# A change to a kernel

A Trainium2 kernel in raw Bass. Each change is traced through the code before it is run; then its result is given, and at the end why.

## The inputs

From the reference program:

~~~python
D_MODEL = 2048
BATCH = 1
SEQ = 128
DEPTH = 2
DEC_BATCH = 1
DEC_SEQ = 256
PAST_LEN = 128
GRID_W = 64
HEAD_DIM = 128
A_Q_HEADS = 8
A_KV_HEADS = 2
B_HEADS = 8
A_WIDTH = A_Q_HEADS * HEAD_DIM
A_KV_WIDTH = A_KV_HEADS * HEAD_DIM
B_WIDTH = B_HEADS * HEAD_DIM
L0_WIDTH = A_WIDTH + B_WIDTH
L0_IN = A_WIDTH + 2 * A_KV_WIDTH + 3 * B_WIDTH + L0_WIDTH
NA_WIN_H = 8
NA_WIN_W = 16
MLA_HEADS = 16
Q_LORA = 512
KV_LORA = 512
QK_NOPE = 128
QK_ROPE = 64
V_DIM = 128
L1_WIDTH = MLA_HEADS * V_DIM
L1_IN = Q_LORA + KV_LORA + QK_ROPE + L1_WIDTH
Q_BLOCK = 128
ROPE_THETA = 10000.0
EPS = 1e-6
NEG_INF = -1e30
kernel_name = 'hybrid_diffusion_prefix_step'
_drawn_inputs = setup_inputs
def setup_inputs(seed: int = 0) -> dict:
    key = jax.random.key(seed)
    ks = jax.random.split(key, 28)
    f32 = jnp.float32
    def nrm(k, shape, scale=1.0):
        return jax.random.normal(k, shape, f32) * scale
    def gain(k, n):
        return 1.0 + 0.05 * jax.random.normal(k, (n,), f32)
    D = D_MODEL
    return {
        'x_prompt': nrm(ks[0], (BATCH, SEQ, D)),
        'x_sample': nrm(ks[1], (DEC_BATCH, DEC_SEQ, D)),
        'cache_l0_a_k': nrm(ks[2], (DEC_BATCH, PAST_LEN, A_KV_HEADS, HEAD_DIM)),
        'cache_l0_a_v': nrm(ks[3], (DEC_BATCH, PAST_LEN, A_KV_HEADS, HEAD_DIM)),
        'cache_l0_b_k': nrm(ks[4], (DEC_BATCH, PAST_LEN, B_HEADS, HEAD_DIM)),
        'cache_l0_b_v': nrm(ks[5], (DEC_BATCH, PAST_LEN, B_HEADS, HEAD_DIM)),
        'cache_l1_ckv': nrm(ks[6], (DEC_BATCH, PAST_LEN, KV_LORA)),
        'cache_l1_krope': nrm(ks[7], (DEC_BATCH, PAST_LEN, QK_ROPE)),
        'c': nrm(ks[8], (DEC_BATCH, D)),
        'c_ctx': nrm(ks[9], (D,)),
        'l0_norm': gain(ks[10], D),
        'l0_ada_w': nrm(ks[11], (D, 3 * D), 0.5 * D ** -0.5),
        'l0_ada_b': nrm(ks[12], (3 * D,), 0.02),
        'l0_w_in': nrm(ks[13], (D, L0_IN), D ** -0.5),
        'l0_q_norm': gain(ks[14], HEAD_DIM),
        'l0_k_norm': gain(ks[15], HEAD_DIM),
        'l0_rpb': nrm(ks[16], (B_HEADS, 2 * NA_WIN_H - 1, 2 * NA_WIN_W - 1), 0.2),
        'l0_w_out': nrm(ks[17], (L0_WIDTH, D), L0_WIDTH ** -0.5),
        'l1_norm': gain(ks[18], D),
        'l1_ada_w': nrm(ks[19], (D, 3 * D), 0.5 * D ** -0.5),
        'l1_ada_b': nrm(ks[20], (3 * D,), 0.02),
        'l1_w_in': nrm(ks[21], (D, L1_IN), D ** -0.5),
        'l1_q_a_norm': gain(ks[22], Q_LORA),
        'l1_w_q_b': nrm(ks[23], (Q_LORA, MLA_HEADS * (QK_NOPE + QK_ROPE)), Q_LORA ** -0.5),
        'l1_kv_a_norm': gain(ks[24], KV_LORA),
        'l1_w_kv_b': nrm(ks[25], (KV_LORA, MLA_HEADS * (QK_NOPE + V_DIM)), KV_LORA ** -0.5),
        'l1_w_out': nrm(ks[26], (L1_WIDTH, D), L1_WIDTH ** -0.5),
        'final_norm': gain(ks[27], D),
    }
def setup_inputs(seed=0):
    import zlib
    import numpy as np
    out = dict(_drawn_inputs(seed))
    spreads = {}
    factors = {'cache_l0_a_k': 8.0,
     'cache_l0_a_v': 8.0,
     'cache_l0_b_k': 38.88,
     'cache_l0_b_v': 32.144,
     'cache_l1_ckv': 5.829,
     'cache_l1_krope': 8.0,
     'l0_q_norm': 8.0,
     'l0_rpb': 64.0,
     'l1_q_a_norm': 8.0,
     'l1_w_q_b': 2.676}
    for name, (base, spread) in spreads.items():
        noise = np.random.default_rng([zlib.crc32(name.encode()), seed]).standard_normal(out[name].shape)
        drawn = base * np.exp(spread * noise) if base else spread * noise
        out[name] = __import__('jax').numpy.asarray(drawn.astype(out[name].dtype))
    for name, factor in factors.items():
        out[name] = (out[name] * factor).astype(out[name].dtype)
    return out
~~~

## The kernel

This version passes the check below. Parts that the changes do not touch are left out, as marked.

~~~python
from contextlib import ExitStack
import numpy as np
import concourse.bass as bass
from concourse import mybir
F32 = mybir.dt.float32
F32R = mybir.dt.float32r
ALU = mybir.AluOpType
ACT = mybir.ActivationFunctionType
X = mybir.AxisListType.X
P = 128
D = 2048
KT = D // P
CH = 512
NT = 3
# ... lines 15 to 17 left out
GRID_W = 64
# ... lines 19 to 24 left out
SLOT = 1024
SPC = KT * CH // SLOT
KPS = SLOT // CH
RAW_RING, HI_RING, ADA_RING = 6, 3, 7
ADA_PAIRS = 5
# ... lines 30 to 36 stand in the diff
SC0 = HEAD ** -0.5
SC1 = (HEAD + ROPE) ** -0.5
GROUP = 4
LATENT = TOK - P
UNITS = GROUP * NT
# ... lines 42 to 44 left out
N_A, N_B, N_OUT, N_GATE, N_H = 2, 2, D // CH, D // CH, 4
EARLY = 12
LAST = 3
Y_CUT = D // 2
W_KV = 0
W_QA = W_KV + SPC
W_A = W_QA + SPC
W_B = W_A + N_A * 2 * SPC
W_O0 = W_B + (N_B * 4 - 1) * SPC
# ... lines 54 to 96 left out
RES_0, ROWS_0 = 1, 1
# ... lines 98 to 108 left out
def need(eng, sem, count):
    if count > 0:
        eng.wait_ge(sem, count)
# ... lines 112 to 118 left out
        self.before = Pair(index - 1) if index > 0 else None
# ... lines 120 to 131 left out
def build(nc, t_in, t_out):
    ctx = ExitStack()
    with ctx:
# ... lines 135 to 192 left out
        rows = sb("rows", [P, 6, CH])
# ... lines 194 to 226 left out
        gathered = sb("gathered", [P, 8])
        column = sb("column", [P, 33])
# ... lines 229 to 237 stand in the diff
        ada_flat = ada.rearrange("p r n -> p (r n)")
        ada_pair = [ada_flat[:, 2 * q * SLOT:2 * (q + 1) * SLOT] for q in range(3)]
# ... lines 240 to 247 left out
        AD = bank("ada_bank")
        S = [bank("scores0"), bank("scores1")]
        TB = bank("turned")
        OB = bank("attended")
        BX = [S[0], S[1], TB, OB]
        PAIR_BANKS = G + [AD]
        QB = [S[0], S[1], OB]
# ... lines 255 to 263 left out
        v_in = [sem(f"v_in{i}") for i in range(V_RING)]; v_used = sem("v_used")
        gv_in = [sem(f"gv_in{i}") for i in range(V_RING)]; gv_used = sem("gv_used")
        column_set = sem("column_set"); summed = sem("summed")
        rows_free = sem("rows_free")
# ... lines 268 to 271 left out
        evac = sem("evac")
# ... lines 273 to 281 left out
        gate_done = sem("gate_done")
# ... lines 283 to 292 left out
        o_made = sem("o_made"); o_gated = sem("o_gated"); o_hi = sem("o_hi"); o_low = sem("o_low")
        grow_out = sem("grow_out"); gbc_in = sem("gbc_in"); res_in = sem("res_in")
        res_done = sem("res_done"); x1_out = sem("x1_out"); x1_last = [sem(f"x1_last{t}") for t in range(NT)]; y_left = sem("y_left"); y_right = sem("y_right"); gained = sem("gained")
        y_out = sem("y_out"); fn_in = sem("fn_in"); lc_in = sem("lc_in"); gain_in = sem("gain_in")
        x1_dram = nc.dram_tensor("x1_scratch", [P, NT, D], F32, kind="Internal").ap()
# ... lines 298 to 316 stand in the diff
        sums_at += [W_O0 + j for j in sorted(sums_in_out)]
        V_END = len(SUMS) * KT
# ... lines 319 to 336 left out
        def stack(head):
            if head < 2 * N_H:
# ... lines 339 to 353 left out
        def _(sp):
# ... lines 355 to 369 left out
            for e in range(1, SLICES):
                for half in range(2):
                    load_w(2 * e - 2 + half)
                    for q in range(2):
                        load_ada(SPC // 2 * e + 2 * half + q)
            load_w(W_A - 2)
            load_w(W_A - 1)
# ... lines 377 to 382 left out
            def load_spare():
                for n, place in enumerate(spare):
                    sp.dma_start(place, t_in["ada_all"][3 * HALVES + n]
# ... lines 386 to 393 stand in the diff
                at = 3 * HALVES + 2 * (KT - V_GATE + v % V_GATE) + v // V_GATE
                sp.dma_start(gate_ring[:, v % V_RING, :], t_in["ada_all"][at]).then_inc(gv_in[v % V_RING], 16)
            for w in range(W_A, W_A + 2):
                load_w(w)
            sp.wait_ge(ada_used, 2 * HALVES)
            in_order = list(visits)
            load_visit(visits[in_order[0]])
            for v in range(V_RING):
                load_sum(v)
            for w in range(W_A + 2, W_END):
                load_w(w)
                slot = w - RAW_RING
                if slot in in_order[:-1]:
                    load_visit(visits[in_order[in_order.index(slot) + 1]])
                for v in range(V_RING, V_END):
                    if sums_at[v - V_RING] == slot:
                        load_sum(v)
                if slot == W_O0 + 2 * SPC:
                    sp.wait_ge(o_done, N_UH)
                    load_spare()
                if slot == W_QL + LAST:
# ... lines 415 to 419 left out
            for t in range(NT):
# ... lines 421 to 425 left out
                sp.dma_start(out[:, Y_CUT:D], u[:, t, Y_CUT:D]).then_inc(y_out, 16)
            sp.wait_ge(y_out, 96)
        @block.tensor
        def _(pe):
# ... lines 430 to 512 left out
            def ada_visit(slot):
                if slot not in visits:
                    return
                q = visits[slot]
                if q == 0:
                    need(pe, rows_free, ROWS_0)
                    need(pe, slice_copied, SLICES)
                for i in range(VISIT):
                    k, half = 2 * q + i // 2, i % 2
                    p = VISIT * q + i
                    landed(pe, p_in, p)
                    for gg in range(2):
# ... lines 525 to 536 stand in the diff
                if k == SHARED - 1:
                    last.then_inc(spare_used, 1)
            def add_partitions(bank_, half, sums):
                for gg in range(2):
                    g = 2 * half + gg
                    for v in range(2):
# ... lines 543 to 555 stand in the diff
                pe.wait_ge(x_free, X_QN)
                for half in range(2):
                    last = add_partitions(S[0], half, [[gate_acc[:, half, v, gg * CH:(gg + 1) * CH]
                                                        for gg in range(2)] for v in range(2)])
                last.then_inc(summed, 1)
            def ada_slice(e, visits):
                for v in visits:
                    if v == 0:
                        need(pe, slice_copied, e)
                    for half in range(2):
                        at = SPC * e + 2 * v + half
                        landed(pe, ada_in, at // 2)
                        slot = ada_pair[at // 2 % ADA_PAIRS][:, at % 2 * SLOT:(at % 2 + 1) * SLOT]
                        for kk in range(KPS):
                            k = 4 * v + 2 * half + kk
                            g = k % 4
                            last = pe.matmul(AD[32 * g:32 * g + 32, :], silu_c[:, k, :],
                                             slot[:, kk * CH:(kk + 1) * CH],
                                             start=(v == 0), stop=(v == 3), tile_position=(0, 32 * g))
                        last.then_inc(ada_used, 1)
            def gather_slice(e):
                need(pe, slice_copied, e + 1)
                need(pe, t_free, T_M + e)
                turn(TB, [rows[:, e % 2, b * P:(b + 1) * P] for b in range(4)]).then_inc(t_done, 1)
            def turn_tokens(k):
                if k >= len(QB):
                    before = k - len(QB)
# ... lines 583 to 608 left out
            def gate_slot(i, j):
# ... lines 610 to 612 left out
                for b in range(GROUP):
                    if j == 0:
                        pe.wait_ge(evac, M_G + i * GROUP + b - 3)
# ... lines 616 to 675 left out
            def first_chunks(e, c, tiles=range(NT)):
                if e == 0 and c == 1:
                    for half in range(2):
                        pe.wait_ge(x0_free[half], KT // 2)
# ... lines 680 to 695 left out
            for i in range(N_A):
# ... lines 697 to 717 left out
                for n in range(UNITS):
                    prob_turn(n0 + n, n % NT, tau + (1 + GROUP + n))
                    if n + 2 < UNITS:
# ... lines 721 to 725 left out
                    for piece in (2 * n, 2 * n + 1):
                        j = piece // NT
                        chunk_slot((W_A + SPC + j + i * (2 * SPC)), j, m + NT, tiles=[piece % NT])
                    for j in beside(n):
                        ada_visit(W_A + SPC + j + i * (2 * SPC))
                attend_a(UNITS - 1)
            for i in range(N_B):
                w0, m = W_B + i * 4 * SPC, (M_B + i * 4 * NT)
                tau, n0 = (T_B + i * T_B_PER), (N_UB + i * UNITS)
                for j in range(3 * SPC):
                    if j == 3 * SPC - 1:
                        need(pe, t_free, tau + 2 * GROUP)
                        if i == N_B - 1:
                            pe.wait_ge(x_free, X_U0 + EARLY)
# ... lines 740 to 747 stand in the diff
                        need(pe, evac, m)
                        turn_in(tau + h, token_blocks(stage[0], h * P))
                    if SPC + 1 <= j < SPC + 5:
                        h = j - SPC - 1
                        need(pe, evac, m + NT)
# ... lines 753 to 755 left out
                    if i == N_B - 1 and early_u0(j):
# ... lines 757 to 765 left out
                for n in range(UNITS):
                    prob_turn(n0 + n, n % NT, tau + (2 * GROUP + n))
                    if n + 2 < UNITS:
# ... lines 769 to 771 left out
                    if i == N_B - 1:
# ... lines 773 to 777 left out
                attend_b(UNITS - 1)
            finish_turned_chunk(X_U0, W_O0, M_O0, UNITS // NT, N_UH, T_H)
            for i in range(N_OUT - 1):
# ... lines 781 to 789 stand in the diff
            first_latent_chunk()
# ... lines 791 to 797 stand in the diff
                if k > 0:
                    pe.matmul(*low, start=False, stop=False)
                last = pe.matmul(AD[:, 0:TOK], kr_pair[:, k].rearrange("p s n -> p (s n)"), act_hi[:, k, :],
# ... lines 801 to 804 left out
            for i in range(N_GATE - 1):
                for j in range(SPC):
                    gate_slot(i, j)
                    if i == 0 and j == 0:
                        pe.wait_ge(evac, M_KR + 1)
# ... lines 810 to 816 stand in the diff
            for j in range(SPC):
                gate_slot(N_GATE - 1, j)
# ... lines 819 to 825 left out
            def rope_chunk(c):
# ... lines 827 to 829 left out
                for j in range(R_SLOTS):
# ... lines 831 to 833 left out
                    for t in range(NT):
                        if j == 0:
                            pe.wait_ge(evac, m + t + 1 - 4)
                        rows_t = slice(t * P, (t + 1) * P)
# ... lines 838 to 846 left out
            def turn_rope(index):
                c = index // 4
                pe.wait_ge(evac, M_R + (c + 1) * NT)
# ... lines 850 to 853 left out
            def pair_product(g, c):
# ... lines 855 to 860 left out
                pe.wait_ge(evac, g.m + c + 1 - 4)
# ... lines 862 to 929 left out
            def pair_attention(g, following):
                for t in range(NT):
# ... lines 932 to 940 left out
                    if following is None:
                        if t == 0:
                            pe.wait_ge(pair_low, PAIR_PRODUCTS * 2 * N_H - 1)
# ... lines 944 to 955 left out
                    if following is None:
                        if t == 0:
                            pe.wait_ge(pair_low, PAIR_PRODUCTS * 2 * N_H)
# ... lines 959 to 983 left out
        def _(act):
# ... lines 985 to 1019 left out
            def evacuate(m, w, outs, scale=1.0, banks=G):
                for t, out in enumerate(outs):
                    tile_done(m, w, t)
                    copy(out, banks[t][:], scale).then_inc(evac, 1)
            def evacuate_gate(m, w, col, tiles=range(NT), banks=G):
                for t in tiles:
                    tile_done(m, w, t)
                    copy(u[:, t, col:col + CH], banks[t][:], 0.5)
                    act.activation(stage[1][:, t, :], banks[t][:], ACT.Tanh, scale=0.5).then_inc(evac, 1)
# ... lines 1029 to 1047 left out
            def square_sums(rows_, sizes, at, width, before):
                for t, tile in enumerate(sizes):
                    if before + t > 0:
                        act.wait_ge(ss_ready, before + t)
# ... lines 1052 to 1061 left out
            def copy_slice(e):
                act.wait_ge(ada_used, SPC * (e + 1))
                need(act, t_done, T_M + e - 1)
                copy(rows[:, e % 2, :], AD[:]).then_inc(slice_copied, 1)
# ... lines 1066 to 1090 left out
            act.wait_ge(evac, NT)
# ... lines 1092 to 1095 left out
            for i in range(N_A):
                m, tau, n0 = (M_A + i * (2 * NT)), (T_A + i * T_A_PER), (N_UA + i * UNITS)
                for j in range(SPC):
# ... lines 1099 to 1106 left out
                    if j == 1:
# ... lines 1108 to 1111 left out
                        copy(k_group, v4[:, :, slice(i * HEAD, i * HEAD + HEAD)]).then_inc(group_copied, 1)
# ... lines 1113 to 1139 left out
            for i in range(N_B):
                m, tau = (M_B + i * 4 * NT), (T_B + i * T_B_PER)
                n0 = (N_UB + i * UNITS)
                for j in range(3 * SPC):
# ... lines 1144 to 1161 left out
                    if i == N_B - 1:
                        for k in early_u0(j):
                            turned_high(X_U0 + k, act_hi[:, k, :], TOK)
# ... lines 1165 to 1171 stand in the diff
                        evacuate_gate(m + (2 * NT), w_gate, i * CH + N_A * CH, [0, 1])
                    prob_copy(n0 + n, n % NT, tau + (2 * GROUP + n))
                    if n + 2 < UNITS:
                        exponent(n0 + (n + 2), (n + 2) % NT, NEAR)
                    if n == 0:
                        evacuate_gate(m + (2 * NT), w_gate, i * CH + N_A * CH, [2])
                    for j in beside(n) if i < N_B - 1 else []:
# ... lines 1179 to 1182 left out
                    if i == N_B - 1 and n % NT == 1:
                        split_hi(W_O0 + 2 + n // NT)
            def chunk_squares(i, res, sums, tiles=range(NT)):
                cols = slice(i * CH, i * CH + CH)
                for t in tiles:
                    need(act, res_done, res + t + 1)
                    need(act, ss_ready, sums + t)
                    act.activation(prob[:, 0:2, :].rearrange("p a n -> p (a n)")[:, 0:CH], u[:, t, cols],
                                   ACT.Square, accum_out=ss[:, slice(i * NT + t, i * NT + t + 1)])\
# ... lines 1192 to 1218 left out
            act.wait_ge(v_used, V_END)
# ... lines 1220 to 1237 left out
            for c in range(2):
                for j in range(4 if c == 0 else 0, SPC):
                    if j == SPC - 1 and c == 0:
                        evacuate(M_QL, (W_QL + j), [stage[0][:, t, :] for t in range(NT)])
                    if j == SPC - 1 and c == 1:
                        act.wait_ge(vb_out, N_B * 16)
                        evacuate((M_QL + NT), (W_QL + SPC + j), [v4[:, kt, :] for kt in KEY_TILE])
                    split_hi(W_QL + c * SPC + j + 2)
            for t in range(NT):
                act.wait_ge(evac, M_QL + 1 + t)
# ... lines 1248 to 1250 left out
            copy(krot, AD[:, 0:TOK]).then_inc(evac, 1)
            split_hi(W_G + 1)
            for t in range(NT):
                act.wait_ge(evac, M_QL + NT + 1 + t)
                act.wait_ge(ss_ready, SS_LAT - 2 * NT + 1 + t)
                act.activation(stage[1][:, t, :], v4[:, KEY_TILE[t], :], ACT.Square,
                               accum_out=ss[:, NT + t:NT + t + 1]).then_inc(ss_ready, 1)
            for i in range(N_GATE):
# ... lines 1259 to 1265 stand in the diff
                            turned_high(X_CKV + j - 4, ckv_hi[:, j - 4, :], KEYS)
                    split_hi(W_G + i * SPC + j + 2)
                act.wait_ge(gate_done, (N_A + N_B) * NT + i * GROUP)
# ... lines 1269 to 1271 left out
                for b in range(GROUP):
# ... lines 1273 to 1279 left out
                    act.activation(gate_tanh[:, b, :], PAIR_BANKS[b][:, 0:TOK], ACT.Tanh, scale=0.5)\
                        .then_inc(evac, 1)
            turned_high(X_KR, kr_hi[:], KEYS)
            act.wait_ge(gate_done, (N_A + N_B) * NT + N_GATE * GROUP)
# ... lines 1284 to 1290 left out
            def rope_high(index):
                act.wait_ge(x_done, X_R + (index if index < 6 else 7) + 1)
                for h in range(2):
                    high, _, half = stack_halves(index, h)
                    copy(high, bank_of(X_R + index)[half, 0:TOK]).then_inc(rope_hi, 1)
            def pair_out(g, c):
# ... lines 1297 to 1303 left out
                if c < 2:
                    copy(qT[:, h + c, 0:P], bank_[:, 0:P], SC1)
                    copy(q_hi[:, h + c, P:TOK], bank_[:, P:TOK], SC1).then_inc(evac, 1)
                elif c < 4:
                    copy(kT[:, h + c - 2, 0:P], bank_[:, 0:P])
                    copy(k_hi[:, h + c - 2, P:KEYS], bank_[:, P:KEYS]).then_inc(evac, 1)
                elif c == 4:
                    copy(v4[:, 0, h * P:(h + 2) * P], bank_[:, 0:2 * P])
                    copy(v_hi[:, 1, h * P:(h + 2) * P], bank_[:, 2 * P:4 * P]).then_inc(evac, 1)
                else:
                    copy(v_hi[:, 2:4, h * P:(h + 2) * P],
                         bank_[:].rearrange("p (t d) -> p t d", t=2)).then_inc(evac, 1)
# ... lines 1316 to 1326 left out
            def turned_p_high(g, n):
                if n < 4:
                    need(act, o_made, 4 * (g.index - 1) + 3 + n % 2)
                if g.index == N_H and n == 2:
                    act.wait_ge(o_low, 2 * N_H)
# ... lines 1332 to 1337 left out
            def pair_attention(g, following):
                for t in range(NT):
# ... lines 1340 to 1346 left out
                    after, m = (g, n + 2) if t < NT - 1 else (following, 0)
# ... lines 1348 to 1378 left out
            def scale_left(t):
                act.wait_ge(rstd_ready, POW_Y + t + 1)
                act.wait_ge(gained, (N_OUT - 1) * NT)
                part = u[:, t, 0:Y_CUT]
                copy(part, part, rstd[:, t:t + 1]).then_inc(y_left, 1)
# ... lines 1384 to 1394 left out
        def _(dve):
# ... lines 1396 to 1434 left out
            def modulation(first, third, gain):
                for which in range(2):
                    x = first + which
                    dve.wait_ge(x_done, x + 1)
                    for v in range(2):
                        part = BX[x % 4][:].rearrange("p (j g q) -> p q g j", j=4, g=4)[:, v]
# ... lines 1441 to 1453 left out
            def modulation_slice(e):
                need(dve, t_done, T_M + e + 1)
                at = slice(KPS * e, KPS * (e + 1))
# ... lines 1457 to 1466 left out
            def add_rows(third_at, used, count):
                dve.wait_ge(used, count)
                dve.wait_ge(rows_in, 8 * 16)
                rows_at = rows[:, third_at, :]
                dve.tensor_tensor(rows_at, AD[:], rows_at, ALU.add).then_inc(rows_free, 1)
            def add_sums(third_at, part, bank_, count):
# ... lines 1473 to 1480 stand in the diff
                    return dve.tensor_scalar(out, slot, scalar, None, ALU.mult)
# ... lines 1482 to 1498 stand in the diff
                half, k = at // V_GATE, at % V_GATE
                landed(dve, gv_in, at)
                need(dve, gv_used, at)
                for v in range(2):
                    acc = gate_acc[:, half, v, :]
                    last = add_product(acc, gate_ring[:, at % V_RING, :], KT - V_GATE + k, v,
# ... lines 1505 to 1517 left out
            def token_sum(t, squares):
# ... lines 1519 to 1522 left out
                dve.tensor_scalar(ms[:, t:t + 1], total, 1.0 / D, EPS, ALU.mult, ALU.add).then_inc(ms_ready, 1)
            def last_residual(t, m, w_end):
# ... lines 1525 to 1528 left out
                dve.tensor_tensor(stage[0][:, t, :], G[t][:], gate_bc[:, min(t, 1), D - CH:D], ALU.mult)\
                    .then_inc(evac, 1)
                dve.wait_ge(evac, m + t + 1)
# ... lines 1532 to 1592 left out
            def finish_gate(m, gates, col, tiles=range(NT)):
                for t in tiles:
                    need(dve, evac, m + t + 1)
                    at = u[:, t, col:col + CH]
                    dve.scalar_tensor_tensor(out=at, in0=stage[1][:, t, :], scalar=1.0, in1=at,
                                             op0=ALU.add, op1=ALU.mult).then_inc(gate_done, 1)
                need(dve, gate_done, gates + tiles[-1] + 1)
            def finish_turned_gate(i):
                for b in range(GROUP):
                    at = gated[:, i * GROUP + b, :]
                    dve.wait_ge(evac, M_G + i * GROUP + b + 1)
                    dve.scalar_tensor_tensor(out=at, in0=gate_tanh[:, b, :], scalar=1.0, in1=at,
                                             op0=ALU.add, op1=ALU.mult).then_inc(gate_done, 1)
                dve.wait_ge(gate_done, (N_A + N_B) * NT + (i + 1) * GROUP)
# ... lines 1607 to 1612 left out
            def finish_turned_chunk(x, xh, w, first):
                split_lo(w + first + 2)
                for k in range(EARLY, KT):
# ... lines 1616 to 1621 stand in the diff
                own.add(dve.tensor_scalar(gain_q[:], gain_q[:], SC0, None, ALU.mult))
                for t in range(NT):
# ... lines 1624 to 1681 left out
            for half in range(2):
                dve.wait_ge(x0_free[half], KT // 2)
# ... lines 1684 to 1694 left out
            for i in range(N_A):
                m, tau, n0 = (M_A + i * (2 * NT)), (T_A + i * T_A_PER), (N_UA + i * UNITS)
                for j in range(SPC):
# ... lines 1698 to 1733 left out
                    if j in sums_in_a:
                        for v in range(2):
                            part_product(i * SPC + sums_in_a[j], v)
                for n in range(UNITS):
                    if n + 2 < UNITS:
# ... lines 1739 to 1743 left out
                    for j in beside(n):
                        split_lo(W_A + SPC + j + 2 + i * (2 * SPC))
                    part_product(i * SPC + 2 + n // 2, n % 2)
                output(n0 + (UNITS - 1), NT - 1, i * CH + (GROUP - 1) * P)
                if i == 0:
                    add_rows(2, p_used, P_END)
            for i in range(N_B):
                m, tau = (M_B + i * 4 * NT), (T_B + i * T_B_PER)
                n0, col = (N_UB + i * UNITS), (N_A + i) * CH
                if i == 0:
                    dve.wait_ge(o_done, n0)
# ... lines 1755 to 1762 stand in the diff
                        maximum(n0 + 1, 1, 0, True)
                    split_lo(W_B + i * 4 * SPC + j + 2)
                    if j in sums_in_b[i]:
                        for v in range(2):
                            part_product(sums_in_b[i][j], v)
                    if i == N_B - 1:
                        for k in early_u0(j):
                            low_block(X_U0, XH_U0, k)
                for n in range(UNITS):
                    if n + 2 < UNITS:
                        maximum(n0 + (n + 2), (n + 2) % NT, (n + 2) // NT, True)
                    if 1 <= n <= NT:
                        finish_gate(m + (2 * NT), ((N_A + i) * NT), col, [n - 1])
                    if n > 0:
                        output(n0 + (n - 1), (n - 1) % NT, col + (n - 1) // NT * P)
                    for j in beside(n) if i < N_B - 1 else []:
                        split_lo(W_B + (i * 4 + 3) * SPC + j + 2)
                    if i == 0 and n in sums_in_units:
                        part_product(sums_in_units[n], n % 2)
                    if i == N_B - 1 and n % NT == 2:
# ... lines 1783 to 1789 stand in the diff
            dve.wait_ge(res_in, 32)
            residual(0)
            for i in range(1, N_OUT - 1):
                for j in range(SPC):
                    split_lo(W_O0 + i * SPC + j + 2)
                    if SPC * i + j in sums_in_out:
                        for v in range(2):
                            part_product(sums_in_out[SPC * i + j], v)
                dve.wait_ge(evac, M_O0 + (i + 1) * NT)
                dve.wait_ge(res_in, 32 * (i + 1))
                residual(i * CH)
# ... lines 1801 to 1807 stand in the diff
            def trunk_sum(t):
                token_sum(t, SS_OUT0 + (N_OUT - 1) * NT)
# ... lines 1810 to 1814 left out
            first, rest = slice(0, D - CH), slice(D - CH, D)
# ... lines 1816 to 1889 left out
            for i in range(N_GATE - 1):
                for j in range(3 if i == 0 else 0, SPC):
# ... lines 1892 to 1898 stand in the diff
                if j < 4:
                    turned_low(X_QN + j, qn_hi[:, j, :], qn_lo[:, j, :], TOK, XH_QN + j)
# ... lines 1901 to 1905 left out
            def rope_low(index):
                for h in range(2):
                    high, low, half = stack_halves(index, h)
                    dve.wait_ge(rope_hi, 2 * index + h + 1)
                    last = dve.tensor_tensor(low, bank_of(X_R + index)[half, 0:TOK], high.bitcast(F32),
                                             ALU.subtract)
                last.then_inc(x_free, 1)
            for c in range(2):
                split_lo(W_R + c * R_SLOTS + 2)
                for t in range(1, NT):
                    dve.wait_ge(evac, M_R + c * NT + t + 1)
# ... lines 1917 to 1924 left out
            def pair_lower(g, c):
                at, bank_ = 2 * g.parity + c % 2, pair_bank(g.index, c)
                dve.wait_ge(evac, g.m + c + 1)
# ... lines 1928 to 1942 left out
            def scale(g, n):
                at = g.n + n
                part = prob[:, at % 3, 0:P if n < 2 else 3 * P]
# ... lines 1946 to 1948 left out
                dve.tensor_scalar(part, part, rinv[:, at % 4:at % 4 + 1], None, ALU.mult).then_inc(p_scaled, 1)
# ... lines 1950 to 1963 left out
            def out_low(g, h):
                head = 2 * g.index + h
                dve.wait_ge(o_hi, head + 1)
                dve.tensor_tensor(act_lo[:, head, :], gated[:, head, :], act_hi[:, head, :].bitcast(F32),
                                  ALU.subtract).then_inc(o_low, 1)
            def pair_attention(g, following):
                for t in range(NT):
# ... lines 1971 to 1991 left out
                    after, m = (g, n + 2) if t < NT - 1 else (following, 0)
# ... lines 1993 to 2030 left out
            dve.wait_ge(evac, M_O1 + NT)
# ... lines 2032 to 2054 left out
            def scale_middle(t):
                dve.wait_ge(rstd_ready, POW_Y + t + 1)
                part = u[:, t, Y_CUT:D - CH]
                dve.tensor_scalar(part, part, rstd[:, t:t + 1], None, ALU.mult).then_inc(y_right, 1)
            def scale_last(t):
                part = u[:, t, D - CH:D]
                dve.scalar_tensor_tensor(out=part, in0=part, scalar=rstd[:, t:t + 1], in1=fnorm[:, D - CH:D],
                                         op0=ALU.mult, op1=ALU.mult).then_inc(y_right, 1)
            for i in range(1, N_OUT - 1):
# ... lines 2064 to 2068 left out
                dve.wait_ge(evac, M_O1 + (i + 1) * NT)
# ... lines 2070 to 2092 left out
        def _(pool):
            def power(at, width):
                need(pool, ms_ready, at + 1)
                part = slice(0, width)
                pool.tensor_tensor(rstd[:, part], ms[:, part], mhalf[:, part], ALU.pow).then_inc(rstd_ready, 1)
# ... lines 2098 to 2105 left out
            pool.memset(rows[:, 2:6, :], 0.0).then_inc(rows_zero, 1)
# ... lines 2107 to 2127 left out
            for g in range(4):
# ... lines 2129 to 2131 left out
                pool.dma_start(rows[group, 3:6, :], bass.AP(b1.tensor, b1.offset + g * CH,
                                                            [[0, 2], [D, 3], [1, CH]])).then_inc(rows_in, 16)
# ... lines 2134 to 2141 left out
            for i in range(N_B):
                m, n0 = (M_B + i * 4 * NT), (N_UB + i * UNITS)
# ... lines 2144 to 2149 left out
                pool.dma_start(kcache[:], kc[:, slice(i * CH, i * CH + CH)]).then_inc(kc_in, 16)
                pool.dma_start(v4[:, 1, :], vc[:, slice(i * CH, i * CH + CH)]).then_inc(vc_in, 16)
# ... lines 2152 to 2156 left out
                    .then_inc(bias_ready, 1)
                need(pool, evac, m + NT)
# ... lines 2159 to 2166 stand in the diff
                pool.wait_ge(grow_out, 32 * (layer + 1))
# ... lines 2168 to 2174 stand in the diff
                pool.dma_start(stage[1][:, 0, :], t_in["x_prompt"][0][:, cols]).then_inc(res_in, 16)
                pool.dma_start(stage[1][:, 1:3, :],
# ... lines 2177 to 2187 left out
            pool.wait_ge(vb_out, N_B * 16)
            pool.dma_start(v4[:, 1, :], t_in["cache_l1_ckv"][0]).then_inc(lc_in, 16)
            pool.dma_start(krows[:, 1, 0, :], t_in["cache_l1_krope"][0]).then_inc(lc_in, 16)
            power(POW_LAT, 2 * NT)
# ... lines 2192 to 2198 stand in the diff
                pool.dma_start(stage[1], x1_dram[:, :, slice(i * CH, i * CH + CH)]).then_inc(res_in, 16)
            for t in range(NT):
                token_power(POW_Y, t)
            pool.wait_ge(side_out, 64)
            pool.wait_ge(kb_out, N_B * 16)
            pool.wait_ge(vb_out, N_B * 16)
# ... lines 2205 to 2208 left out
SS_OUT0 = (1 + 1 + N_A) * NT
SS_LAT = SS_OUT0 + N_OUT * NT + 2 * NT
def token_order():
    column, row = np.meshgrid(np.arange(GRID_W), np.arange(4), indexing="ij")
    token = row * GRID_W + column
    return np.concatenate([token[GRID_W // 2 - 1::-1].reshape(-1), token[GRID_W // 2:].reshape(-1)])
def slots(w, columns):
    out = []
    for c in columns:
        part = w[:, c:c + CH].reshape(KT // KPS, KPS, P, CH)
        out.append(part.transpose(0, 2, 1, 3).reshape(KT // KPS, P, SLOT))
    return out
def lay_out(x):
# ... lines 2222 to 2248 left out
    rows = np.stack([f["l0_ada_w"], f["l1_ada_w"]]).reshape(2, KT, P, 3, 2, SLOT)\
# ... lines 2250 to 2302 left out
~~~

## The check

Each version is built for the chip and then run in the instruction-level simulator with its race detector on. The run must end, and the outputs must be finite and agree with the reference within bounds. A version can fail by a data race, a semaphore race, a deadlock, NaN or inf, wrong values, a read of memory that it has not written, or a refusal by the build. The simulator fills memory that was never written with NaN and refuses most reads of bytes that still belong to an earlier tile.

## Change 1, to the kernel above

~~~diff
--- before.py
+++ after.py
@@ -30,7 +30,8 @@
 V_RING, P_RING = 3, 4
 SHARED = 2
 V_GATE = KT - SHARED
-SUMS = [(4, 0), (4, 1), (3, 0), (3, 1)]
+SUMS = [(4, 0), None, (4, 1), (3, 0), (3, 1)]
+VISITED = KT // 2
 SLICES = KT // KPS
 HALVES = 2 * KT
 EPS = 1e-6
@@ -229,9 +230,10 @@
         late_acc = sb("late_acc", [P, 2, CH], F32, at=late_at)
         bias_acc = sb("bias_acc", [P, 2, 2, CH], F32, at=bias_at)
         halves = ada.rearrange("p r (g n) -> p r g n", g=2)
-        early_of = [[rows[:, 0:2, :], u[:, 0:2, D - CH:D]], [halves[:, 0], halves[:, 1]],
-                    [halves[:, 2], halves[:, 3]], [halves[:, 2], halves[:, 3]]]
-        sums_of = early_of[:2] + [[rows[:, 0:2, :], late_acc[:]], [bias_acc[:, 0], bias_acc[:, 1]]]
+        gate_of = [[halves[:, 0], halves[:, 1]], [halves[:, 2], halves[:, 3]]]
+        scale_of = [[rows[:, 0:2, :], u[:, 0:2, D - CH:D]], [halves[:, 0], halves[:, 1]]]
+        early_shift = [halves[:, 2], halves[:, 3]]
+        shift_of = [[rows[:, 0:2, :], late_acc[:]], [bias_acc[:, 0], bias_acc[:, 1]]]
         spare_k = sb("spare_k", [P, 2, 2, CH], F32, at=kT_at)
         spare_q = sb("spare_q", [P, 2, CH], F32, at=qT_at)
         spare = [spare_k[:, 0], spare_k[:, 1], spare_q[:], v4[:, 2:4, :]]
@@ -298,19 +300,16 @@
         gate_dram = nc.dram_tensor("gate_scratch", [2, 2, D], F32, kind="Internal").ap()
         block = ctx.enter_context(nc.Block())
         VISIT = 4
-        visits = {W_A + 2 * q + 1: q for q in range(SPC)}
-        P_END = 2 * KT
+        visits = {W_A + 2 * q + 1: q for q in range(VISITED // 2)}
+        P_END = 2 * VISITED
         sums_in_a = {5: 0, 6: 1}
-        sums_in_b = [{j: KT + n for n, j in enumerate(j for j in range(2, 23) if j % 4 != 1)},
-                     {j: 2 * KT + 4 + n
-                      for n, j in enumerate((2, 3, 4, 5, 6, 7, 8, 9, 11, 13, 15, 16, 18, 19, 20, 22))}]
-        sums_in_units = {n: 2 * KT + (n - 2) // 2 for n in range(2, 10)}
-        sums_in_out = {SPC * i + j: 3 * KT + 4 + 6 * (i - 1) + n
-                       for i, places in ((1, (0, 1, 2, 4, 5, 6)), (2, (0, 1, 2, 4, 5)))
-                       for n, j in enumerate(places)}
-        sums_in_out = {at: v + 1 for at, v in sums_in_out.items()}
-        sums_in_out[UNITS // NT] = 3 * KT + 4
-        V_MOVED = [None, None, 3 * KT - 2, 3 * KT + 4]
+        sums_in_b = [{j: KT + n for n, j in enumerate(j for j in range(23) if j != 16)},
+                     {j: 2 * KT + 10 + n for n, j in enumerate(j for j in range(23) if j != 20)}]
+        sums_in_units = {n: 2 * KT + 6 + (n - 2) // 2 for n in range(2, 10)}
+        out_places = [SPC * i + j for i, places in ((0, range(UNITS // NT, SPC)), (1, (0, 1, 2, 4, 5, 6)),
+                                                    (2, (0, 1, 2, 4, 5, 6))) for j in places]
+        sums_in_out = {at: 4 * KT + n for n, at in enumerate(out_places)}
+        V_MOVED = 4 * KT - 2
         sums_at = [W_A + i * 2 * SPC + j for i in range(N_A) for j in (5, 6, 8, 9, 11, 12, 13, 15)]
         sums_at += [W_B + j for j in sums_in_b[0]] + [W_B + 3 * SPC + j for j in (2, 3, 5, 6)]
         sums_at += [W_B + 4 * SPC + j for j in sums_in_b[1]]
@@ -386,8 +385,12 @@
                                  .rearrange("p (g n) -> p g n", g=2)).then_inc(spare_in, 16)
             def load_sum(v):
                 need(sp, v_used, v + 1 - V_RING)
-                third, half = SUMS[v // KT]
-                at = (third - 2) * HALVES + 2 * (v % KT) + half
+                if SUMS[v // KT] is None:
+                    half, k = divmod(v % KT, KT - VISITED)
+                    at = 2 * (VISITED + k) + half
+                else:
+                    third, half = SUMS[v // KT]
+                    at = (third - 2) * HALVES + 2 * (v % KT) + half
                 sp.dma_start(v_ring[:, v % V_RING, :], t_in["ada_all"][at]).then_inc(v_in[v % V_RING], 16)
             def load_gate_sum(v):
                 need(sp, gv_used, v + 1 - V_RING)
@@ -525,12 +528,12 @@
                         g = 2 * half + gg
                         last = pe.matmul(AD[32 * g:32 * g + 32, :], silu_c[:, k, :],
                                          p_ring[:, p % P_RING, gg * CH:(gg + 1) * CH], start=(k == 0),
-                                         stop=(k == KT - 1), tile_position=(0, 32 * g))
+                                         stop=(k == VISITED - 1), tile_position=(0, 32 * g))
                     last.then_inc(p_used, 1)
             def spare_row(k):
                 pe.wait_ge(spare_in, 2 * SHARED * 16)
                 if k == 0:
-                    pe.wait_ge(rows_free, ROWS_0 + 3)
+                    pe.wait_ge(rows_free, ROWS_0 + 4)
                 for g in range(4):
                     last = pe.matmul(AD[32 * g:32 * g + 32, :], silu_c[:, k, :], spare[2 * k + g // 2][:, g % 2],
                                      start=(k == 0), stop=(k == SHARED - 1), tile_position=(0, 32 * g))
@@ -543,13 +546,12 @@
                         last = pe.matmul(bank_[32 * g:32 * g + 32, :], column[:, 1 - v:33 - v], sums[v][gg],
                                          start=(v == 0), stop=(v == 1), tile_position=(0, 32 * g))
                 return last
-            def third_sums(n):
+            def row_sums(sums_of, used, free):
                 pe.wait_ge(column_set, 1)
-                pe.wait_ge(v_used, 2 * KT * (n + 1))
-                need(pe, rows_free, ROWS_0 + 1 + n)
+                pe.wait_ge(v_used, used)
+                pe.wait_ge(rows_free, free)
                 for half in range(2):
-                    last = add_partitions(AD, half, [[a[:, gg, :] for gg in range(2)]
-                                                     for a in sums_of[2 * n + half]])
+                    last = add_partitions(AD, half, [[a[:, gg, :] for gg in range(2)] for a in sums_of[half]])
                 last.then_inc(summed, 1)
             def gate_sums():
                 pe.wait_ge(gv_used, 2 * V_GATE)
@@ -740,8 +742,12 @@
                         near_score(n0, 0, 0)
                         near_score(n0 + 1, 0, 1)
                     chunk_slot((w0 + j), j % SPC, m + (NT * (j // SPC)))
-                    if i == 1 and j == 0:
-                        third_sums(0)
+                    if i == 0 and j == 16:
+                        pe.wait_ge(evac, m)
+                        row_sums(gate_of, 2 * KT, ROWS_0 + 1)
+                    if i == 1 and j == 6:
+                        pe.wait_ge(evac, m)
+                        row_sums(scale_of, 3 * KT, ROWS_0 + 2)
                     ada_visit(w0 + j)
                     if 1 <= j < 5:
                         h = j - 1
@@ -781,9 +787,9 @@
                 for j in range(SPC if i < N_OUT - 2 else SPC - LAST):
                     chunk_slot((W_O0 + SPC + j + i * SPC), j, (M_O0 + NT + i * NT))
                     if i == N_OUT - 2 and j == 0:
-                        third_sums(1)
+                        row_sums(shift_of, 5 * KT, ROWS_0 + 3)
                     if i == N_OUT - 2 and j == 2:
-                        pe.wait_ge(rows_free, ROWS_0 + 3)
+                        pe.wait_ge(rows_free, ROWS_0 + 4)
                         for which in range(2):
                             turn_out((X_MOD1 + which), [rows[:, 3 + which, b * P:(b + 1) * P] for b in range(4)])
             last_slots(W_QL, {SPC - 3: [0], SPC - 2: [1]})
@@ -791,7 +797,7 @@
             for j in range(SPC):
                 chunk_slot((W_QL + SPC + j), j, (M_QL + NT))
             w = W_KR
-            pe.wait_ge(rows_free, ROWS_0 + 4)
+            pe.wait_ge(rows_free, ROWS_0 + 5)
             need(pe, lo_ready, w + 1)
             for k in range(KT):
                 low = (AD[0:ROPE, 0:TOK], kr_pair[:, k, 0], act_lo[:, k, :])
@@ -810,7 +816,7 @@
                         turn_out(X_KROW, [krot[:, t * P:(t + 1) * P] for t in range(NT)])
                     if i == N_GATE - 2 and j == 6:
                         gate_sums()
-            pe.wait_ge(rows_free, ROWS_0 + 5)
+            pe.wait_ge(rows_free, ROWS_0 + 6)
             pe.wait_ge(qn_ready, N_A * NT + NT)
             pe.wait_ge(kvn_ready, 2)
             pe.wait_ge(lc_in, 32)
@@ -1165,7 +1171,7 @@
                 act.wait_ge(kb_out, 16 * (i + 1))
                 need(act, t_done, tau + 2 * GROUP)
                 if i == N_B - 1:
-                    act.wait_ge(rows_free, ROWS_0 + 2)
+                    act.wait_ge(rows_free, ROWS_0 + 3)
                 w_gate = w
                 for n in range(UNITS):
                     if n == 0:
@@ -1259,7 +1265,7 @@
                 for j in range(SPC if i < N_GATE - 1 else SPC - 1):
                     if i == N_GATE - 1:
                         if j == 0:
-                            act.wait_ge(rows_free, ROWS_0 + 5)
+                            act.wait_ge(rows_free, ROWS_0 + 6)
                         if j < 4:
                             turned_high(X_QN + j, qn_hi[:, j, :], TOK)
                         else:
@@ -1473,8 +1479,6 @@
                 dve.wait_ge(summed, count)
                 rows_at = rows[part, third_at, :]
                 dve.tensor_tensor(rows_at, bank_[part, :], rows_at, ALU.add).then_inc(rows_free, 1)
-            def add_third(n):
-                add_sums(SUMS[2 * n][0], slice(None), AD, n + 1)
             def add_product(out, slot, k, v, before):
                 scalar = silu_c[:, k, v:v + 1]
                 if before is None:
@@ -1482,17 +1486,25 @@
                 return dve.scalar_tensor_tensor(out=out, in0=slot, scalar=scalar, in1=before,
                                                 op0=ALU.mult, op1=ALU.add)
             def part_product(at, v):
-                part, k = at // KT, at % KT
+                part, k, row = at // KT, at % KT, at % KT
                 slot = v_ring[:, at % V_RING, :].rearrange("p (g n) -> p g n", g=2)
-                moved = V_MOVED[part]
-                out = sums_of[part][v] if moved is None or at >= moved else early_of[part][v]
-                before = early_of[part][v] if moved is None or at <= moved else out
+                if part == 1:
+                    half, k = divmod(k, KT - VISITED)
+                    row = VISITED + k
+                    before = out = gate_of[half][v]
+                elif part in (0, 2):
+                    before = out = scale_of[part // 2][v]
+                elif part == 3:
+                    out = early_shift[v] if at < V_MOVED else shift_of[0][v]
+                    before = early_shift[v] if at <= V_MOVED else out
+                else:
+                    before = out = shift_of[1][v]
                 if v == 0:
                     landed(dve, v_in, at)
                     need(dve, v_used, at)
-                    if at == V_MOVED[2]:
+                    if at == V_MOVED:
                         need(dve, t_done, T_B + T_B_PER + 2 * GROUP)
-                last = add_product(out, slot, k, v, None if k == 0 else before)
+                last = add_product(out, slot, row, v, None if k == 0 else before)
                 if v == 1:
                     last.then_inc(v_used, 1)
             def gate_product(at):
@@ -1616,6 +1628,8 @@
                     low_block(x, xh, k)
                 for j in range(first + 1, SPC):
                     split_lo(w + j + 2)
+                    for v in range(2):
+                        part_product(sums_in_out[j], v)
             def key_norms():
                 dve.wait_ge(ss_ready, 2 * NT)
                 dve.wait_ge(const_in, CONSTS * 16)
@@ -1755,8 +1769,10 @@
                     own.add(dve.memset(prob[:, :, NEAR:3 * P], 0.0))
                     own.sync()
                 for j in range(3 * SPC):
-                    if i == 1 and j == 1:
-                        add_third(0)
+                    if i == 0 and j == 17:
+                        add_sums(2, slice(None), AD, 1)
+                    if i == 1 and j == 8:
+                        add_sums(4, slice(None), AD, 2)
                     if j == 3 * SPC - 1:
                         dve.wait_ge(bias_ready, i + 1)
                         maximum(n0, 0, 0, True)
@@ -1783,7 +1799,7 @@
                         split_lo(W_O0 + 2 + n // NT)
                 output(n0 + (UNITS - 1), NT - 1, col + (GROUP - 1) * P)
             for v in range(2):
-                part_product(V_MOVED[3], v)
+                part_product(sums_in_out[UNITS // NT], v)
             finish_turned_chunk(X_U0, XH_U0, W_O0, UNITS // NT)
             dve.wait_ge(evac, M_O0 + NT)
             dve.wait_ge(gbc_in, 32)
@@ -1801,7 +1817,7 @@
             for j in range(SPC - 2):
                 split_lo(W_QL - SPC + j + 2)
                 if j == 1:
-                    add_third(1)
+                    add_sums(3, slice(None), AD, 3)
                 if j == 3:
                     modulation(X_MOD1, 3, 3)
             dve.wait_ge(res_in, 32 * N_OUT)
@@ -1892,7 +1908,7 @@
                     split_lo(W_G + j + 2 + i * SPC)
                     gate_products(W_G + j + i * SPC)
                     if i == N_GATE - 2 and j == 7:
-                        add_sums(5, slice(None), S[0], 3)
+                        add_sums(5, slice(None), S[0], 4)
                 finish_turned_gate(i)
             done = N_GATE - 1
             for j in range(SPC):
@@ -2159,8 +2175,8 @@
                 pool.dma_start(kb[:, slice(i * CH, i * CH + CH)], stage[1][:, 0, :]).then_inc(kb_out, 16)
                 need(pool, evac, m + 2 * NT)
                 pool.dma_start(vb[:, slice(i * CH, i * CH + CH)], v4[:, 0, :]).then_inc(vb_out, 16)
-            def gate_rows(layer, third, after):
-                pool.wait_ge(rows_free, ROWS_0 + 1 + 4 * layer)
+            def gate_rows(layer, third, free, after):
+                pool.wait_ge(rows_free, free)
                 for v in range(2):
                     pool.dma_start(gate_dram[layer, v].rearrange("(g n) -> g n", g=4),
                                    rows[v:v + 97:32, third, :]).then_inc(grow_out, 16)
@@ -2168,7 +2184,8 @@
                 pool.wait_ge(*after)
                 for v in range(2):
                     to_all(gate_bc[:, v, :], gate_dram[layer, v], gbc_in)
-            gate_rows(0, 2, (v_used, V_MOVED[3] + 1))
+            gate_rows(0, 2, ROWS_0 + 3, (v_used, V_MOVED + 1))
+            pool.wait_ge(gate_done, (N_A + N_B) * NT)
             for i in range(N_OUT):
                 need(pool, res_done, (RES_0 + i * NT))
                 cols = slice(i * CH, i * CH + CH)
@@ -2192,7 +2209,7 @@
             pool.wait_ge(kvn_ready, 2)
             pool.dma_start(t_out["ckv"][0], v4[:, 0, :]).then_inc(side_out, 16)
             pool.dma_start(t_out["krope"][0], krows[:, 0, 0, :]).then_inc(side_out, 16)
-            gate_rows(1, 5, (o_low, 2 * 2 * N_H))
+            gate_rows(1, 5, ROWS_0 + 6, (o_low, 2 * 2 * N_H))
             to_all(fnorm[:], t_in["final_norm"], fn_in)
             for i in range(N_OUT):
                 need(pool, res_done, (RES_0 + (N_OUT + i) * NT))
~~~

### Trace

1. The hunks, in order.
- Constants: `SUMS` grows to five parts with `None` second, and `VISITED` = 8.
- Accumulators: `gate_of`, `scale_of`, `early_shift` and `shift_of` replace `early_of`/`sums_of`, over `halves` 0..3, `rows[:, 0:2]`, a piece of `u`, `late_acc` and `bias_acc`.
- Schedule: `visits` drops to 4, `P_END` to 16, the tables `sums_in_b`, `sums_in_units` and `sums_in_out` change, and `V_MOVED` = 62.
- SP: `load_sum` gets an index for the `None` part.
- PE: the `stop` flag; `spare_row` waits R+4 (R = `ROWS_0`); `row_sums` replaces `third_sums` and stands at B0 j=16, B1 j=6 and slot W_O0+24; waits become R+4, R+5, R+6.
- ACT: waits become R+3 and R+6.
- DVE: `part_product`, products in `finish_turned_chunk`, `add_sums` at B0 j=17, B1 j=8, later chunks.
- Pool: `gate_rows` takes `free`, and a `gate_done` wait is added.

2. Does every product run once, in order? KT=16, SPC=8, UNITS=12, so V_END=80.
- A gives `i*8+0,1` and `i*8+2+n//2` up to 7, so 0..15.
- B0 has 22 places (j=16 skipped), giving 16..37. Units n=2..9 give 38..41.
- B1 has 22 places (j=20 skipped), giving 42..63.
- `out_places` has 4+6+6=16 entries, giving 64..79.
- 64 runs in `part_product(sums_in_out[UNITS // NT], v)`, 65..67 in `finish_turned_chunk` for j=5..7, and 68..79 in the loop over i=1,2.
- `sums_at` has 16+22+4+22+16=80 entries and rises. The count closes, given the one printed call of that helper.

3. Is the third-2 sum complete and not doubled? Visits q=0..3 cover k=2q+i//2, so 0..7, with p=0..15. `add_rows(2, p_used, P_END)` waits for 16, and `stop` falls on k=7. Part 1: v=16 gives half 0, k 0, load index 16. v=23 gives index 30. v=24 gives half 1, k 0, index 17. v=31 gives 31. `row = VISITED + k` selects `silu_c` rows 8..15, and `None if k == 0` starts a fresh accumulator at v=16 and v=24. Both halves of rows 8..15 are covered exactly once.

4. Can the gate sums race on AD or on `halves`? v=31 falls at B0 j=15. PE at j=16 waits `v_used` ≥ 32 and `rows_free` ≥ R+1, the latter from `add_rows` having read AD. DVE at j=17 waits `summed` ≥ 1 before v=32, which overwrites `halves` 0,1 as `scale_of[1]`. The PE reads are therefore complete before that overwrite. `rows[:, 2]` is read and rewritten after a chain R+1 → PE → `summed`, so the same-engine dependency on DVE carries a semaphore, as the Trainium skill's VectorE page demands for a read after write.

5. Can that pair deadlock? PE at j=16 needs low parts that DVE split at j=14. DVE at j=15 first does the split of slot 17, which needs the high part in a ring of three, so PE past slot 14; it is. The load of v=31 is issued at slot W_B+12, weight index W_B+18, and needs product 28. PE's new wait `evac, m` counts only evacuations before B0. PE then meets its increment without DVE j=17. No cycle appears.

6. Scale sums. v=42 is B1 j=0, so v=47 is j=5. PE at j=6 waits for 48 and R+2. DVE runs v=48, 49 at j=6, 7 into `halves` 2,3, whose gate contents PE had read before `summed` 1. `add_sums(4, ..., 2)` at j=8 gives R+3. Part 0 sits in `rows[:, 0:2]` and `u[:, 0:2, D - CH:D]` until then. ACT's gate evacuation writes that `u` piece only after its R+3 wait, and `rows[:, 0:2]` is next written at v=62, n=20, j=21. That is after DVE's wait at j=8.

7. The move of the shift accumulator. For v=48..61 output and input are `early_shift`. At v=62 input is early and output is `shift_of[0]`. At 63 both are `shift_of[0]`. The `t_done` wait for `late_acc` is at `at == V_MOVED`, on v==0 before either write; turns up to tau+8 are issued by j=12, so it is reachable at j=21. `bias_acc` is first written by v=64 after the B1 units, the same point where the former product 52 first wrote it. Each product waits `v_used, at`, ordering it after the previous one.

8. Shift sums. v=79 is at chunk i=2, j=6, slot W_O0+22. PE waits for 80 at slot W_O0+24, with R+3; DVE takes `summed` 3 at j=1 of that last chunk, giving R+4. PE turns rows 3 and 4 after R+4. The spare rows wait R+4, the KR product R+5, and `gate_sums` uses count 4 and R+6. All numbers shift by one consistently. ACT's `v_used, V_END` wait moves with the last product from j=5 to j=6; the split just before it on ACT is left out, though the following printed loop starts already in W_QL.

9. Pool released too early? Formerly `v_used` 53 came after the B1 units. Now 63 comes at B1 j=21. What did the old wait cover? First, the accumulators: if `gate_bc` (16 KiB) lies on `halves` 0..3, also 16 KiB, the last accesses are PE's scale read (R+3) and v=62 (`v_used` 63), both waited for. Second, `stage[1]`: ACT writes gate tanh there during the units and DVE reads it. The added `gate_done` ≥ 12 stands before the residual DMA and closes that. `gate_done` counts completed reads, and ACT's gate evacuation itself waits for `kb_out`. The placement of `gate_bc` is left out, so another overlap cannot be excluded.

10. Earlier writes of `halves` 2,3, now B0 j=8 instead of the units. All uses of the ada ring ended with `ada_used` 64 before the visits, and the visits ended before `add_rows`. The layout lines are left out; nothing printed lives there.

11. Operand legality. `row_sums` uses the same [P,CH] movings and quadrant tile positions. Each g clears only its own quadrant of AD, with `start` on v==0, so the four groups do not clear each other, as the PSUM page of the Trainium skill gives the zero region. DVE reads one PSUM input.

12. Weighing. No printed line gives a fault. The riskiest new access is DVE's v=32 write into `halves` 0,1 straight after the gate sums, closed by `add_sums(2, slice(None), AD, 1)` at j=17. Next is the residual DMA into `stage[1]`, closed by `pool.wait_ge(gate_done, (N_A + N_B) * NT)`. The remaining doubt is the hidden placement of `gate_bc` and ACT's hidden order. The forecast is a pass.

Verdict before the run: it passes the check (chance of passing: 82 in 100).

### Result

The version passed the check. It also gave the right result on a Trainium2 chip.

## Why change 1 passed

A near version failed with a data race:

~~~text
RaceCondition: Single-core race (core 0)
WRITE(st_69) without proper synchronization with prior op WRITE(st_69) that updates res_in to 16, but this WRITE only waited on res_in >= 0. The prior op is SDMA packets on SWDGE queue 0 (qPoolDynamic) engines 0,1,2,3,4,5,6,7,8,9,10,11,12,13,14,15 (#33 on engine 0).
Prior Instruction I-13468 :  PL DMACopy wait:S[res_done]>=1 out=[dt.float32@st_69_set+1536:[[3072, 128], [1, 512]]] in=[dt.float32@in_x_prompt_set:[[2048, 128], [1, 512]]] queue=qPoolDynamic mode=Copy oob_is_err=True cce_op=AluOpType.bypass single_packet=False ant_dge_precooked=False  update:S[res_in]+=16
[cut]
~~~

From that version to this one:

~~~diff
--- before.py
+++ after.py
@@ -2186,4 +2186,5 @@
                     to_all(gate_bc[:, v, :], gate_dram[layer, v], gbc_in)
             gate_rows(0, 2, ROWS_0 + 3, (v_used, V_MOVED + 1))
+            pool.wait_ge(gate_done, (N_A + N_B) * NT)
             for i in range(N_OUT):
                 need(pool, res_done, (RES_0 + i * NT))
~~~

The easiest break was Pool's early release. Formerly `gate_rows` waited for `v_used` 53, and product 52 ran after the B1 units, hence after every `finish_gate`. Now `V_MOVED + 1` = 63 is reached by product 62 at B1 j=21, before the units in which ACT writes its tanh into `stage[1]` and DVE reads it. `rows_free` at `ROWS_0 + 3` comes earlier still, at j=8.

The near version lacks only `pool.wait_ge(gate_done, (N_A + N_B) * NT)`. Its message names I-13468, the `x_prompt` DMA to `st_69_set+1536`. With a row of 3072 elements, 1536 is the start of `stage[1]`. The only wait printed on that DMA is `S[res_done]>=1`, and Pool's earlier waits in `gate_rows`, for `rows_free` and `v_used`, do not cover the B1 units. The second write is cut; it is likely ACT's gate tanh, which has no wait on `res_in`.

`gate_done` reaches 12 only when DVE has finished reading the last of the three B1 tiles. Each such read waited for ACT's `evac`, so both accesses precede the DMA. The rule comes from code and message: a wait whose increment is moved earlier no longer covers what stands in program order between its new increment and its old one.

The rest holds through `add_sums` at j=17 and j=8, each placed before the product that reuses its accumulator, and through the raised `rows_free` counts: by one at the waits that were kept, and by two, from `ROWS_0 + 1` to `ROWS_0 + 3`, at Pool's layer-0 `gate_rows`.

The trace in hindsight. The forecast was right. Step 9 decided it: it asked what the wait for 53 had covered, found the B1 units behind it and closed `stage[1]` with `gate_done` ≥ 12. Recounted: products 0..79, 62 at B1 j=21, 79 at slot W_O0+22 with PE's wait at W_O0+24, and `summed` 1 to 4 all agree. The words "All numbers shift by one consistently" in step 8 hold for the `rows_free` and `summed` counts named there, not for Pool's layer-0 `gate_rows` count, which rises by two. Steps 8, 9 and 10 left ACT's order, the place of `gate_bc` and the ada layout to lines left out; the passing run reports no conflict there in the simulator, and the chip run gave the right result.

To carry over. When a change reschedules the work that raises a semaphore, list every buffer which the old wait protected only because of where its increment stood in program order, and find for each a wait on its own last reader.
